# A change to a kernel

A Trainium2 kernel in raw Bass. Each change is traced through the code before it is run; then its result is given, and at the end why.

## The inputs

From the reference program:

~~~python
D_MODEL = 1024
BATCH = 1
SEQ = 256
DEPTH = 2
CTX_LEN = 256
GRID_W = 64
HEAD_DIM = 64
AXIS_DIM = HEAD_DIM // 2
ATTN_WIDTH = D_MODEL // 2
N_Q_HEADS = ATTN_WIDTH // HEAD_DIM
N_KV_HEADS = N_Q_HEADS // 4
KV_WIDTH = N_KV_HEADS * HEAD_DIM
FOURIER_WIDTH = D_MODEL // 4
FOURIER_GROUP = 64
N_FOURIER_GROUPS = FOURIER_WIDTH // FOURIER_GROUP
GMLP_WIDTH = D_MODEL // 4
GMLP_HEAD = 64
N_GMLP_HEADS = GMLP_WIDTH // GMLP_HEAD
CHUNK = 128
Q_BLOCK = 128
MIX_WIDTH = ATTN_WIDTH + FOURIER_WIDTH + GMLP_WIDTH
IN_WIDTH = ATTN_WIDTH + 2 * KV_WIDTH + FOURIER_WIDTH + 2 * GMLP_WIDTH
SPLITS = [ATTN_WIDTH, ATTN_WIDTH + KV_WIDTH, ATTN_WIDTH + 2 * KV_WIDTH,
          ATTN_WIDTH + 2 * KV_WIDTH + FOURIER_WIDTH,
          ATTN_WIDTH + 2 * KV_WIDTH + FOURIER_WIDTH + GMLP_WIDTH]
D_FF = 4 * D_MODEL
ROPE_THETA = 10000.0
EPS = 1e-6
MOBA_HEADS = 4
DIFF_HEADS = 4
DSA_HEADS = 4
DIFF_V_DIM = 2 * HEAD_DIM
IDX_HEADS = 8
IDX_DIM = 64
MOBA_BLOCK = 256
MOBA_TOPK = 3
def setup_inputs(seed=0):
    out = dict(first_inputs(seed))
    for name, value in second_inputs(seed + 1).items():
        if name != "x":
            out[name + "_2"] = value
    return out
def setup_inputs(seed=0):
    import zlib
    import numpy as np
    out = dict(_drawn_inputs(seed))
    spreads = {}
    factors = {'norm1_g': 5.821,
     'norm2_g': 3.144,
     'q_norm_g': 8.0,
     'k_norm_g': 8.0,
     'gmlp_v_g': 8.0,
     'b_spatial': 8.0,
     'q_norm_g_2': 11.096,
     'k_norm_g_2': 10.555,
     'diff_lambda_2': 3.998,
     'diff_subln_g_2': 8.0,
     'ffn_norm_g_2': 7.93}
    for name, (base, spread) in spreads.items():
        noise = np.random.default_rng([zlib.crc32(name.encode()), seed]).standard_normal(out[name].shape)
        drawn = base * np.exp(spread * noise) if base else spread * noise
        out[name] = __import__('jax').numpy.asarray(drawn.astype(out[name].dtype))
    for name, factor in factors.items():
        out[name] = (out[name] * factor).astype(out[name].dtype)
    return out
~~~

## The kernel

This version passes the check below. Parts that the changes do not touch are left out, as marked.

~~~python
from contextlib import ExitStack
import numpy as np
import concourse.bass as bass
from concourse import mybir
F32 = mybir.dt.float32
F32R = mybir.dt.float32r
BF16 = mybir.dt.bfloat16
ALU = mybir.AluOpType
ACT = mybir.ActivationFunctionType
AX = mybir.AxisListType
P = 128
D = 1024
KT = D // P
# ... lines 14 to 20 left out
RAW, SPLIT = 4, 4
BODY = 4
WIDE = KT // 2
CW = 256
# ... lines 25 to 32 left out
CONSTS = dict(ident=P, dft_n=TT * 2 * NT, dft_c=P, dft_s=P, cos1=TT * DH, sin1=TT * DH, cos2=TT * DH, sin2=TT * DH,
              mask=NT, sel=2)
def constant_table():
    t = {k: np.zeros((P, w), np.float32) for k, w in CONSTS.items()}
    t["ident"][:] = np.eye(P)
# ... lines 38 to 48 left out
    row, col = np.floor(pos / 64)[:, None] * inv, (pos % 64)[:, None] * inv
    inv2 = (np.float32(1.0) / (np.float32(10000.0) ** (np.arange(0, 64, 2, dtype=np.float32) / np.float32(64))))
    ang2 = pos[:, None] * inv2.astype(np.float32)
    for name, f, a in (("cos1", np.cos, 0), ("sin1", np.sin, 1), ("cos2", np.cos, 0), ("sin2", np.sin, 1)):
        parts = [row, row, col, col] if name[-1] == "1" else [ang2, ang2]
# ... lines 54 to 60 stand in the diff
        self.n, self.it, self.step, self.last = {}, None, {}, {}
    def __call__(self, name, k=0):
        v = self.n.get(name, 0) + k
        s = self.step.get(name, 0)
        return v + self.it * s if self.it is not None and s else v
    def static(self, name):
        return self.n.get(name, 0)
    def add(self, name, k=1):
        self.n[name] = self.n.get(name, 0) + k
    def begin(self, it, step):
        self.it, self.step, self.last = it, step, dict(self.n)
# ... lines 72 to 96 left out
def build(nc, A, consts, out, debug=None):
    top = ExitStack()
    with top:
        def sb(name, shape, dt=F32, stack=top):
            return stack.enter_context(nc.sbuf_tensor(name, shape, dt))
        def sem(name):
            return top.enter_context(nc.semaphore(name))
        residual = sb("residual", [P, KT, 2 * NT])
        act_hi = sb("act_hi", [P, KT, NT], F32R)
        act_lo = sb("act_lo", [P, KT, NT], F32R)
# ... lines 107 to 110 left out
        cols, at = {}, 0
# ... lines 112 to 114 left out
        ident, sel, mask = cols["ident"], cols["sel"], cols["mask"]
# ... lines 116 to 119 left out
        cond = sb("cond", [P, KT, P], F32R)
        k_t = sb("k_t", [P, NKV1, 2 * NT])
        v_rows = sb("v_rows", [P, 2 * TT, NKV1 * DH])
        mod = sb("mod", [P, 48, 2])
        mscale = sb("mscale", [P, 2, KT, 2])
        norm_g = sb("norm_g", [P, 2, KT])
# ... lines 126 to 128 left out
        norm2_g = sb("norm2_g", [P, 2, KT])
# ... lines 130 to 136 left out
        mask_b = sb("mask_b", [P, P], BF16)
        neg_max = sb("neg_max", [P, 64])
        total = sb("total", [P, 64])
        lam = sb("lam", [P, 8])
        best = sb("best", [P, 8])
# ... lines 142 to 148 stand in the diff
            kdup = sb("kdup", [P, TT, 2 * NKV1, DH], stack=s)
            probs1 = sb("probs1", [P, 4, 2 * NT], stack=s)
            probs_t1 = sb("probs_t1", [P, 3, 2 * TT, P], stack=s)
            four = sb("four", [P, 2, 2 * NT], stack=s)
            w_sp_t = sb("w_sp_t", [P, 4, P], stack=s)
            gates = sb("gates", [P, TT, 512], stack=s)
            gtmp = sb("gtmp", [P, TT, 512], stack=s)
            head_sq1 = sb("head_sq1", [P, 2, 512], stack=s)
            rope_a1 = sb("rope_a1", [P, 2, 512], stack=s)
            rope_b1 = sb("rope_b1", [P, 2, 512], stack=s)
            cos_g1 = sb("cos_g1", [P, 2, TT, DH], stack=s)
            sin_g1 = sb("sin_g1", [P, 2, TT, DH], stack=s)
        with ExitStack() as s:
            proj2 = sb("proj2", [P, TT, IN2], stack=s)
            pairs_t = sb("pairs_t", [P, 21, NT], stack=s)
            ikdup = sb("ikdup", [P, TT, 2, DH], stack=s)
            seen = sb("seen", [P, TT, NT], BF16, stack=s)
            relu_t = sb("relu_t", [P, 2, NT], stack=s)
            score = sb("score", [P, TT, NT], stack=s)
            diff_rows = sb("diff_rows", [P, TT, 4 * P], stack=s)
            diff_sq = sb("diff_sq", [P, 4 * P], stack=s)
            cos_g2 = sb("cos_g2", [P, 6, TT, DH], stack=s)
            sin_g2 = sb("sin_g2", [P, 6, TT, DH], stack=s)
            with ExitStack() as s2:
                head_sq2 = sb("head_sq2", [P, 2, 512], stack=s2)
                rope_a2 = sb("rope_a2", [P, 2, 512], stack=s2)
                rope_b2 = sb("rope_b2", [P, 2, 512], stack=s2)
            with ExitStack() as s2:
                probs2 = sb("probs2", [P, 6, NT], stack=s2)
                probs_t2 = sb("probs_t2", [P, 3, TT, P], stack=s2)
        with ExitStack() as s:
            hid_hi = sb("hid_hi", [P, FF1 // P, NT], F32R, stack=s)
            hid_lo = sb("hid_lo", [P, FF1 // P, NT], F32R, stack=s)
            fa = sb("fa", [P, 2, 2 * NT], stack=s)
            fb = sb("fb", [P, 2, 2 * NT], stack=s)
            wide = sb("wide", [P, KT, NT], stack=s)
        bank = [top.enter_context(nc.psum_tensor(f"bank{i}", [P, 512], F32)) for i in range(8)]
# ... lines 186 to 189 left out
        drained_act = sem("drained_act")
# ... lines 191 to 209 left out
        cond_in = sem("cond_in")
        params_in = sem("params_in")
        params2_in = sem("params2_in")
        preset = sem("preset")
# ... lines 214 to 221 stand in the diff
        rope_cos = sem("rope_cos")
        gates_ready = sem("gates_ready")
        tables_ready = sem("tables_ready")
        rows_ready = sem("rows_ready")
# ... lines 226 to 253 left out
        A_ = A
        TOTAL = [0]
        def program(ph):
            ph.load()
            ph.params(0)
            for l in range(DEPTH):
                ph.ada(l)
                ph.modulation(l)
# ... lines 262 to 292 left out
        class Phases:
# ... lines 294 to 306 left out
            def chunks(self, kind, count):
                self.n.add("chunks", count)
                if kind in ("rows1", "rows2", "ada"):
                    self.n.add("drained_act", count)
                if kind == "relu2":
                    self.n.add("drained_act", count)
# ... lines 313 to 316 left out
            def modulation(self, l): self.n.add("mod", 1)
# ... lines 318 to 320 left out
            def rows(self, plan, w, l):
                self.n.add("chunks", len(plan))
                self.n.add("drained_act", len(plan))
# ... lines 324 to 338 left out
            def finish(self): pass
# ... lines 340 to 427 left out
        class Sync(Phases):
            def load(self):
                super().load()
                self.e.dma_start(rows_in[:, 0:TT, :], A_["x"][0].rearrange("(t p) n -> p t n", p=P)).then_inc(inputs_in, 16)
                self.e.dma_start(rows_in[:, TT:, :], A_["ctx"][0].rearrange("(t p) n -> p t n", p=P)).then_inc(inputs_in, 16)
                self.e.dma_start(const[:], consts).then_inc(consts_in, 16)
            def chunk_loads(self, count, pieces, tail=0):
                e, n = self.e, self.n
                base = n.static("chunks")
                def body(j, at):
                    slot = (base + j) % RAW
                    if n.static("chunks") >= RAW:
                        e.wait_ge(lo_ready, n("halves", -2 * (RAW - 1)))
                    for dst, src in pieces(slot, j, at):
                        e.dma_start(dst, src).then_inc(raw_loaded[slot], 16)
# ... lines 443 to 455 left out
            def up(self, kind, count, w):
# ... lines 457 to 460 left out
                def pieces(slot, j, at):
                    dst = tiles(raw[:, slot, :], KT)
                    yield dst[:, :, 0:P], gate[:, :, bass.ds(at * P, P)]
                    yield dst[:, :, P:2 * P], up_[:, :, bass.ds(at * P, P)]
                self.chunk_loads(count, pieces)
            def rows(self, plan, w, l):
                src = w[l].rearrange("(k p) n -> p k n", p=P)
                def pieces(slot, j, at):
                    c = plan[j]
                    for h in range(2):
                        yield (tiles(raw[:, slot, :], KT)[:, 4 * h:4 * h + 4, 0:c["wd"]],
                               src[:, 4 * h:4 * h + 4, c["col"]:c["col"] + c["wd"]])
                self.chunk_loads(len(plan), pieces, len(plan))
            def down(self, kind, count, w, s, gate, norm_next):
                src = w["w"][w["l"]].rearrange("(c k p) n -> p c k n", p=P, k=2)
                last = w["w"][w["l"]].rearrange("(k p) n -> p k n", p=P)[:, 2 * count - KT:, :]
                def pieces(slot, j, at):
                    c = j - (count - WIDE)
                    for k in range(2):
                        if c < 0:
                            yield tiles(raw[:, slot, :], 2)[:, k, :], src[:, at, k, :]
                        else:
                            yield tiles(raw[:, slot, :], KT)[:, 4 * k:4 * k + 4, :], last[:, 4 * k:4 * k + 4, c * CW:(c + 1) * CW]
                self.chunk_loads(count, pieces, WIDE)
                self.n.add("residual", KT)
            def modulation(self, l):
                super().modulation(l)
            def finish(self):
                for i in range(2):
                    self.e.wait_ge(final_rows, 2 * TT * (i + 1))
                    self.e.dma_start(out[0].rearrange("(t p) n -> p t n", p=P)[:, :, i * 512:(i + 1) * 512],
                                     rows_in[:, 0:TT, i * 512:(i + 1) * 512]).then_inc(stored, 16)
                self.e.wait_ge(stored, 2 * 16)
        class Pool(Phases):
            def load(self):
                super().load()
                nc.gpsimd.memset(ones[:], 1.0).then_inc(preset, 1)
                nc.gpsimd.memset(neg_half[:], -0.5).then_inc(preset, 1)
                for i, name in enumerate(("c", "c_ctx")):
                    src = A_["c"][0] if name == "c" else A_["c_ctx"]
                    self.e.dma_start(cond_raw[:, 0, :, i], src.rearrange("(k p) -> p k", p=P), allow_slow_non_contiguous=True).then_inc(cond_in, 16)
                self.e.wait_ge(preset, 2)
            def ada(self, l):
                if l == 0:
# ... lines 505 to 511 stand in the diff
                if l:
                    e.wait_ge(residual_new, self.n("residual"))
                for i, k in enumerate(("norm1_g", "norm2_g")):
                    e.dma_start(norm_g[:, i, :], A_[k][l].rearrange("(k p) -> p k", p=P), allow_slow_non_contiguous=True).then_inc(params_in, 16)
                at = 0
                for k, w in (("q_norm_g", DH), ("k_norm_g", DH), ("gmlp_v_g", 256)):
                    e.dma_start(gains1[:, at:at + w], A_[k][l:l + 1, :].broadcast_to([P, w])).then_inc(params_in, 16)
                    at += w
                e.dma_start(w_sp[:], A_["w_spatial"][l].rearrange("h p q -> p h q")).then_inc(params_in, 16)
                e.dma_start(b_sp[:], A_["b_spatial"][l].rearrange("h p -> p h"), allow_slow_non_contiguous=True).then_inc(params_in, 16)
                super().params(l)
            def params2(self, l):
# ... lines 524 to 526 left out
                for i, k in enumerate(("attn_norm_g_2", "ffn_norm_g_2")):
                    e.dma_start(norm2_g[:, i, :], A_[k][l].rearrange("(k p) -> p k", p=P), allow_slow_non_contiguous=True).then_inc(params2_in, 16)
                for i, k in enumerate(("q_norm_g_2", "k_norm_g_2")):
                    e.dma_start(gains2[:, :, i, :], A_[k][l:l + 1].broadcast_to([P, 3, DH])).then_inc(params2_in, 16)
                e.dma_start(tiles(lam_in[:], 4), A_["diff_lambda_2"][l:l + 1].broadcast_to([P, 4, DH])).then_inc(params2_in, 16)
                e.dma_start(sub_g[:], A_["diff_subln_g_2"][l:l + 1, :].broadcast_to([P, P])).then_inc(params2_in, 16)
# ... lines 533 to 549 left out
            def rows(self, plan, w, l):
# ... lines 551 to 554 left out
                for j, c in enumerate(plan):
                    n.add("drained_act", 1)
                    h = c.get("heads")
                    if h:
                        e.wait_ge(drained_act, n("drained_act"))
# ... lines 560 to 562 left out
                        nc.gpsimd.tensor_tensor(heads_of(tiles(h["a"][:, r % 2, 0:TT * h["n"] * DH], TT)), x,
                                                h["cos"].unsqueeze(2).broadcast_to([P, TT, h["n"], DH]), ALU.mult).then_inc(rope_cos, 1)
# ... lines 565 to 584 left out
        class Scalar(Phases):
# ... lines 586 to 588 left out
            def order(self, ins):
                ins.then_inc(act_order, 1)
                self.n.add("act_order", 1)
                self.e.wait_ge(act_order, self.n("act_order"))
            def split(self, k, halves=(0, 1)):
                n, e = self.n, self.e
                c = n.static("chunks") + k
                e.wait_ge(raw_loaded[c % RAW], self.loaded(c, k))
                for h in halves:
                    if 2 * c + h >= SPLIT:
                        e.wait_ge(multiplied, n("halves", 2 * k + h + 1 - SPLIT))
                    nc.scalar.copy(w_hi[:, (2 * c + h) % SPLIT, :], raw[:, c % RAW, h * 1024:(h + 1) * 1024]).then_inc(hi_ready, 1)
            def loaded(self, c, k):
                v = 32 * (c // RAW + 1)
                s = self.n.step.get("chunks", 0)
                return v + self.n.it * (32 * (s // RAW)) if self.n.it is not None and s else v
            def stream(self, count, kind, drain, extra=None, tail=0, finish=None, early=False):
                n = self.n
                self.catch_up()
                def body(j, at):
                    if drain:
                        self.e.wait_ge(multiplied, n("halves", 2))
                        drain(j, at)
                    if n.static("chunks") + 2 < TOTAL[0]:
                        if j < count - 1:
                            self.split(2)
                        elif early:
                            self.split(2, (0,))
                    if finish:
                        finish(j, at)
                    n.add("chunks", 1)
                    n.add("halves", 2)
                run_chunks(self.e, n, count, dict(chunks=1, halves=2, **(extra or {})), body, max(tail, 1))
                self.behind = ((1,) if early else (0, 1)) if n.static("chunks") + 1 < TOTAL[0] else ()
# ... lines 623 to 626 left out
            def load(self):
                super().load()
                e = self.e
                e.wait_ge(cond_in, 32)
                nc.scalar.activation(cond_raw[:, 1, :, :], cond_raw[:, 0, :, :], ACT.Exp, scale=-1.0).then_inc(cond_exp, 1)
                self.split(0)
# ... lines 633 to 641 stand in the diff
                self.stream(24, "ada", drain, dict(drained_act=1))
            def up(self, kind, count, w):
                n, e = self.n, self.e
                if kind == "relu2":
                    def drain(j, at):
                        if j >= 2:
                            e.wait_ge(hidden, n("hidden", -1))
                        nc.scalar.activation(fa[:, j % 2, :], bank[j % 4][:], ACT.Relu).then_inc(drained_act, 1)
                        n.add("drained_act", 1)
                        n.add("hidden", 1)
                        e.wait_ge(drained_act, n("drained_act"))
                        e.wait_ge(preset, 2)
                        nc.scalar.activation(hid_hi[:, bass.ds(at * 2, 2), :], tiles(fa[:, j % 2, :], 2),
                                             ACT.Square).then_inc(squared, 1)
                    self.stream(count, kind, drain, dict(drained_act=1, hidden=1))
                else:
                    def drain(j, at):
# ... lines 659 to 661 left out
                        self.order(nc.scalar.activation(ex, bank[j % 4][:, 0:NT], ACT.Exp, scale=-1.0))
                        nc.scalar.add(ex, ex, 1.0).then_inc(gate_exp, 1)
                    def finish(j, at):
                        n.add("hidden", 1)
                        n.add("gated", 1)
                        e.wait_ge(gated, n("gated"))
                        e.wait_ge(preset, 2)
                        nc.scalar.copy(hid_hi[:, bass.ds(at, 1), :], tiles(fb[:, j % 2, 0:NT], 1)).then_inc(gate_hi, 1)
                    self.stream(count, kind, drain, dict(hidden=1, gated=1, act_order=1), finish=finish)
            def down(self, kind, count, w, s, gate, norm_next):
                n, e = self.n, self.e
                def finish(j, at):
                    if norm_next and j >= count - WIDE:
                        self.square(s, j - (count - WIDE), True)
                self.stream(count, kind, None, tail=WIDE, finish=finish, early=True)
                n.add("residual", KT)
# ... lines 678 to 683 left out
            def norm(self, s, b, which, summed):
# ... lines 685 to 692 left out
                for k in range(KT):
                    e.wait_ge(modulated, KT * n("norm") + k + 1)
# ... lines 695 to 702 left out
            def turn_out(self, dst, src, scale=None):
                n, e = self.n, self.e
                e.wait_ge(turned, n("turned", 1))
                if scale is None:
                    nc.scalar.copy(dst, src).then_inc(turned_out, 1)
# ... lines 708 to 710 left out
            def mix_out(self, b, k):
                nc.scalar.copy(act_hi[:, k:k + 2, :], tiles(b, 2)).then_inc(mix_hi, 1)
            def rows(self, plan, w, l):
# ... lines 714 to 717 left out
                def drain(j, at):
# ... lines 719 to 728 left out
                    if "v_kept" in c:
                        nc.scalar.copy(v_rows[:, c["v_kept"]:c["v_kept"] + TT, :], src[:, :, P:2 * P]).then_inc(v_kept, 1)
                        n.add("v_kept", 1)
                    nc.scalar.copy(proj[:, :, c["col"]:c["col"] + c["wd"]], src).then_inc(drained_act, 1)
                    n.add("drained_act", 1)
                def finish(j, at):
                    if j < len(plan) and "gelu" in plan[j]:
                        e.wait_ge(gelu_in, n("gelus", 1))
                        g = gtmp[:, :, 256 * plan[j]["gelu"]:256 * (plan[j]["gelu"] + 1)]
                        nc.scalar.activation(g, g, ACT.Tanh, scale=float(np.sqrt(2 / np.pi))).then_inc(gelu_tanh, 1)
                        n.add("gelus", 1)
                    if 0 <= j - 3 < len(roped):
                        h = roped[j - 3]
                        w_ = h["out"].shape[1]
                        self.turn_out(h["out"], tiles(bank[4 + (j - 3) % 2][:, 0:w_ * NT], w_), h["scale"])
                    if proj is proj2 and INDEX_AT <= j < INDEX_AT + 8:
                        for i in range(2 * (j - INDEX_AT), 2 * (j - INDEX_AT) + 2):
                            wd = (i // IH + 1) * P
                            e.wait_ge(logit_full, n("logits", 1))
                            if i >= 2:
                                e.wait_ge(logit_used, n("logits", -1))
                            nc.scalar.activation(relu_t[:, i % 2, 0:wd], bank[6 + i % 2][:, 0:wd], ACT.Relu).then_inc(logit_relu, 1)
                            n.add("logits", 1)
                self.stream(len(plan), "rows", drain, None, len(plan), finish)
# ... lines 753 to 755 left out
            def attention(self, items, probs, probs_t):
# ... lines 757 to 773 left out
                def out_(j):
                    done = items[j]["done"] if j >= 0 else None
                    if done and not isinstance(done[1], tuple):
                        e.wait_ge(mixed, i0 + j + 1)
                        self.mix_out(bank[done[0]][:], done[1])
                exps(0)
                exps(1)
                for j, it in enumerate(items):
# ... lines 782 to 786 left out
                    nc.scalar.copy(probs_t[:, j % 3, 0:w, :], tiles(bank[4 + j % 2][:, 0:w * P], w)).then_inc(prob_t, 1)
# ... lines 788 to 795 left out
            def fourier(self):
                n, e = self.n, self.e
                for i in range(2):
                    e.wait_ge(dft_full, 2 * n("fourier") + i + 1)
                    nc.scalar.copy(four[:, i, :], bank[i][:]).then_inc(dft_out, 1)
# ... lines 801 to 823 left out
            def finish(self):
                n, e = self.n, self.e
                for i in range(2):
                    for t in range(TT):
                        e.wait_ge(turned, n("turned", 1))
                        for q in range(2):
                            nc.scalar.copy(rows_in[:, t, i * 512 + q * 256:i * 512 + (q + 1) * 256],
                                           bank[i + 2 * t][:, q * 256:(q + 1) * 256]).then_inc(final_rows, 1)
                        n.add("turned", 1)
        class Vector(Phases):
            def order(self, ins):
                ins.then_inc(dve_order, 1)
                self.n.add("dve_order", 1)
                self.e.wait_ge(dve_order, self.n("dve_order"))
            def split(self, k, halves=(0, 1)):
                n, e = self.n, self.e
                c = n.static("chunks") + k
                for h in halves:
                    e.wait_ge(hi_ready, n("halves", 2 * k + h + 1))
                    slot = (2 * c + h) % SPLIT
                    nc.vector.tensor_tensor(w_lo[:, slot, :], raw[:, c % RAW, h * 1024:(h + 1) * 1024],
                                            w_hi[:, slot, :].bitcast(F32), ALU.subtract).then_inc(lo_ready, 1)
            def stream(self, count, drain, extra=None, tail=0, finish=None, early=False):
                n = self.n
                self.catch_up()
                def body(j, at):
                    if drain:
                        drain(j, at)
                    if n.static("chunks") + 2 < TOTAL[0]:
                        if j < count - 1:
                            self.split(2)
                        elif early:
                            self.split(2, (0,))
                    if finish:
                        finish(j, at)
                    n.add("chunks", 1)
                    n.add("halves", 2)
                run_chunks(self.e, n, count, dict(chunks=1, halves=2, **(extra or {})), body, max(tail, 1))
                self.behind = ((1,) if early else (0, 1)) if n.static("chunks") + 1 < TOTAL[0] else ()
# ... lines 863 to 866 left out
            def load(self):
                n, e = self.n, self.e
                for k in range(KT):
# ... lines 870 to 872 left out
                nc.vector.tensor_copy(ident_b[:], ident)
                nc.vector.tensor_copy(mask_b[:], causal(0))
                self.order(nc.vector.memset(cond[:].bitcast(mybir.dt.uint32), 0))
                e.wait_ge(cond_exp, 1)
                self.order(nc.vector.tensor_scalar(cond_raw[:, 1], cond_raw[:, 1], 1.0, None, ALU.add))
                self.order(nc.vector.reciprocal(cond_raw[:, 1], cond_raw[:, 1]))
                e.wait_ge(cond_in, 32)
                self.order(nc.vector.tensor_tensor(cond_raw[:, 2], cond_raw[:, 0], cond_raw[:, 1], ALU.mult))
                self.order(nc.vector.tensor_copy(cond[:, :, 0:2], cond_raw[:, 2]))
                nc.vector.tensor_tensor(cond[:, :, 2:4], cond_raw[:, 2], cond[:, :, 0:2].bitcast(F32),
                                        ALU.subtract).then_inc(cond_ready, 1)
# ... lines 884 to 895 stand in the diff
                    self.order(nc.vector.tensor_scalar(mscale[:, i], sc, 1.0, None, ALU.add))
                    self.order(nc.vector.tensor_tensor(mscale[:, i], mscale[:, i],
                                                       norm_g[:, i, :].unsqueeze(2).broadcast_to([P, KT, 2]), ALU.mult))
                n.add("mod", 1)
            def up(self, kind, count, w):
                n, e = self.n, self.e
                if kind == "relu2":
                    def drain(j, at):
                        e.wait_ge(drained_act, n("drained_act", 1))
                        self.order(nc.vector.tensor_tensor(fb[:, j % 2, :], fa[:, j % 2, :], fa[:, j % 2, :], ALU.mult))
                    def finish(j, at):
                        n.add("drained_act", 1)
                        n.add("hidden", 1)
                        e.wait_ge(squared, n("squared", 1))
                        n.add("squared", 1)
                        nc.vector.tensor_tensor(hid_lo[:, bass.ds(at * 2, 2), :], tiles(fb[:, j % 2, :], 2),
                                                hid_hi[:, bass.ds(at * 2, 2), :].bitcast(F32), ALU.subtract).then_inc(hidden, 1)
                    self.stream(count, drain, dict(drained_act=1, hidden=1, squared=1, dve_order=1), finish=finish)
                else:
                    def drain(j, at):
                        ex, b, f = fa[:, j % 2, 0:NT], bank[j % 4], fb[:, j % 2, 0:NT]
                        e.wait_ge(gate_exp, n("silus", 1))
                        self.order(nc.vector.reciprocal(ex, ex))
                        self.order(nc.vector.tensor_tensor(ex, b[:, 0:NT], ex, ALU.mult))
                        nc.vector.tensor_tensor(f, b[:, NT:2 * NT], ex, ALU.mult).then_inc(gated, 1)
                    def finish(j, at):
                        f = fb[:, j % 2, 0:NT]
                        n.add("silus", 1)
                        n.add("hidden", 1)
                        n.add("gated", 1)
                        e.wait_ge(gate_hi, n("silus"))
                        nc.vector.tensor_tensor(hid_lo[:, bass.ds(at, 1), :], tiles(f, 1),
                                                hid_hi[:, bass.ds(at, 1), :].bitcast(F32), ALU.subtract).then_inc(hidden, 1)
                    self.stream(count, drain, dict(silus=1, hidden=1, gated=1, dve_order=2), finish=finish)
            def down(self, kind, count, w, s, gate, norm_next):
                n, e = self.n, self.e
                def finish(j, at):
                    c = j - (count - WIDE)
                    if c < 0:
                        return
                    e.wait_ge(multiplied, n("halves", 2))
                    for d in (2 * c, 2 * c + 1):
                        x = residual[:, d, s * NT:(s + 1) * NT]
                        src = tiles(bank[4 + c][:], 2)[:, d % 2, :]
                        if gate is None:
                            nc.vector.tensor_tensor(x, src, x, ALU.add).then_inc(residual_new, 1)
                        else:
                            nc.vector.scalar_tensor_tensor(x, src, mod[:, gate + d, s:s + 1], x, ALU.mult, ALU.add).then_inc(residual_new, 1)
                self.stream(count, None, None, WIDE, finish, True)
                n.add("residual", KT)
            def norm(self, s, b, which, summed):
# ... lines 947 to 949 left out
                nc.vector.tensor_scalar(variance[:, 0:TT], bank[0][:, 0:TT], 1.0 / D, EPS, ALU.mult, ALU.add).then_inc(var_ready, 1)
# ... lines 951 to 956 left out
                def low(k):
                    e.wait_ge(norm_hi, KT * n("norm") + k + 1)
# ... lines 959 to 995 left out
            def rows(self, plan, w, l):
# ... lines 997 to 999 left out
                k0 = n.static("drained_act")
# ... lines 1001 to 1011 left out
                def first_half(j):
# ... lines 1013 to 1025 left out
                    e.wait_ge(drained_act, k0 + j + 1)
# ... lines 1027 to 1061 left out
                def gelu_a(c, j):
# ... lines 1063 to 1065 left out
                    e.wait_ge(drained_act, k0 + j + 1)
# ... lines 1067 to 1094 left out
                def finish(j, at):
                    if 0 <= j - 1 < len(roped):
                        second_half(j - 1)
                    if 0 < j <= len(plan) and "gelu" in plan[j - 1]:
                        gelu_b(plan[j - 1])
                    if len(plan) == 6 and j == 5:
                        gelu_c()
                    if not block2:
                        return
                    if j == 3:
                        self.order(nc.vector.tensor_scalar(proj2[:, :, IW:IW + IH], proj2[:, :, IW:IW + IH],
                                                           float(np.float32(IH ** -0.5)), None, ALU.mult))
                    if INDEX_AT <= j < INDEX_AT + 8:
                        for i in range(2 * (j - INDEX_AT), 2 * (j - INDEX_AT) + 2):
                            self.index_score(i)
                    if j >= SEARCH_AT:
                        for _ in range(2):
                            self.search(0)
                self.round = [0, 0]
                self.stream(len(plan), drain, None, len(plan), finish)
# ... lines 1115 to 1117 left out
                n.add("drained_act", len(plan))
# ... lines 1119 to 1141 left out
            def attention(self, items, probs, beside=None):
# ... lines 1143 to 1156 left out
                def out_(j):
                    done = items[j]["done"] if j >= 0 else None
                    if done and isinstance(done[1], tuple):
                        e.wait_ge(mixed, i0 + j + 1)
                        nc.vector.tensor_copy(diff_rows[:, done[1][1], :], bank[done[0]][:]).then_inc(diff_drained, 1)
                    elif done:
                        self.mix_out(bank[done[0]][:], done[1])
# ... lines 1164 to 1202 left out
            def params2(self, l):
# ... lines 1204 to 1213 left out
                self.order(nc.vector.tensor_scalar(lam[:, 4:5], lam[:, 4:5], init, None, ALU.add))
                self.order(nc.vector.tensor_scalar(sub_g[:], sub_g[:], 1.0 - init, None, ALU.mult))
            def attend2(self, l):
                n, e = self.n, self.e
                def norm_rows(t, part):
                    x = tiles(diff_rows[:, t, :], 4)
                    v = variance[:, 8 * t:8 * t + 4]
                    if part == 0:
                        e.wait_ge(diff_drained, TT * l + t + 1)
                        self.order(nc.vector.tensor_tensor(tiles(diff_sq[:], 4), x, x, ALU.mult))
                        self.order(nc.vector.tensor_reduce(v, tiles(diff_sq[:], 4), AX.X, ALU.add))
# ... lines 1225 to 1227 left out
                    self.order(nc.vector.tensor_tensor(x, x, rstd[:, 8 * t:8 * t + 4].unsqueeze(2).broadcast_to([P, 4, P]), ALU.mult))
                    nc.vector.tensor_tensor(x, x, sub_g[:].unsqueeze(1).broadcast_to([P, 4, P]), ALU.mult).then_inc(rows_ready, 1)
# ... lines 1230 to 1239 left out
        class Tensor(Phases):
            def three(self, o, w, x, first):
                for i, (a, b) in enumerate(((0, 0), (0, 1), (1, 0))):
                    ins = nc.tensor.matmul(o, w[a], x[b], start=first and i == 0, stop=True, skip_group_check=True)
                return ins
            def stream(self, count, multiply, free=None, extra=None, tail=0, after=None):
                n, e = self.n, self.e
                def body(j, at):
                    if free is not None and (j >= 4 or n.it is not None):
                        e.wait_ge(free[0], n(free[1], -3))
                    for h in range(2):
                        e.wait_ge(lo_ready, n("halves", h + 1))
                        slot = (2 * n.static("chunks") + h) % SPLIT
                        multiply(j, at, h, w_hi[:, slot, :], w_lo[:, slot, :]).then_inc(multiplied, 1)
                    n.add("chunks", 1)
                    n.add("halves", 2)
# ... lines 1256 to 1263 stand in the diff
            def load(self):
                n, e = self.n, self.e
                e.wait_ge(inputs_in, 32)
                e.wait_ge(consts_in, 16)
                e.wait_ge(preset, 2)
                for k in range(KT):
                    for t in range(2 * TT):
                        ins = nc.tensor.transpose(bank[k][:, t * P:(t + 1) * P], rows_in[:, t, k * P:(k + 1) * P], ident)
                    ins.then_inc(turned, 1)
                n.add("turned", 8)
# ... lines 1274 to 1295 stand in the diff
                    for k in range(4):
                        if j == 0:
                            e.wait_ge(norm_lo, KT * (n("norm") - 1) + 4 * h + k + 1)
                        x = [a[:, 4 * h + k, :] for a in (act_hi, act_lo)]
                        for t in range(2):
# ... lines 1301 to 1303 left out
                self.stream(count, multiply, (drained_act, "drained_act") if kind == "relu2" else (gated, "gated"))
                n.add("hidden", count)
            def down(self, kind, count, w, s, gate, norm_next):
                n, e = self.n, self.e
                src = (act_hi, act_lo) if kind == "mix" else (hid_hi, hid_lo)
                def multiply(j, at, h, hi, lo):
# ... lines 1310 to 1314 left out
                    if c < 0:
                        x = [a[:, bass.ds(at * 2 + h, 1), :] for a in src]
                        for d in range(KT):
# ... lines 1318 to 1320 left out
                    for k in range(4):
                        x = [a[:, 2 * count - KT + 4 * h + k, :] for a in src]
# ... lines 1323 to 1326 left out
                self.stream(count, multiply, tail=WIDE)
                n.add("residual", KT)
            def norm(self, s, b, which, summed):
                n, e = self.n, self.e
                for i, k in enumerate((0, KT - 2, KT - 1)):
# ... lines 1332 to 1335 left out
                    for t in range(TT):
                        ins = nc.tensor.matmul(bank[0][:, t:t + 1], wide[:, k, t * P:(t + 1) * P], ones[:, 0:1],
                                               start=i == 0 and t == 0, stop=True, skip_group_check=True)
# ... lines 1339 to 1343 left out
            def turn(self, b, srcs, wait=True):
# ... lines 1345 to 1347 left out
                for i, x in enumerate(srcs):
                    ins = nc.tensor.transpose(b[:, i * P:(i + 1) * P], x, ident)
                ins.then_inc(turned, 1)
                n.add("turned", 1)
            def rows(self, plan, w, l):
                n, e = self.n, self.e
                roped = [c["heads"] for c in plan if "heads" in c]
                def multiply(j, at, h, hi, lo):
                    wd = plan[j]["wd"]
                    for k in range(4):
                        if j == 0:
                            e.wait_ge(norm_lo, KT * (n("norm") - 1) + 4 * h + k + 1)
                        for t in range(TT):
                            x = [a[:, 4 * h + k, t * P:(t + 1) * P] for a in (act_hi, act_lo)]
# ... lines 1362 to 1368 stand in the diff
                        self.turn(bank[4 + (j - 2) % 2], roped[j - 2]["turn"])
                    if roped[0]["block"] == 2 and INDEX_AT <= j < INDEX_AT + 8:
                        for i in range(2 * (j - INDEX_AT), 2 * (j - INDEX_AT) + 2):
                            t, h = divmod(i, IH)
                            wd = (t + 1) * P
                            if i == 0:
                                e.wait_ge(turned_out, n("turned") - (j - 1) + 3)
                            if i >= 2:
                                e.wait_ge(logit_relu, n("logits", -1))
                            nc.tensor.matmul(bank[6 + i % 2][:, 0:wd], pair("iq", h, t * P, wd),
                                             pairs_t[DH * (h % 2):DH * (h % 2) + DH, PAIR["ik"], 0:wd], start=True, stop=True).then_inc(logit_full, 1)
# ... lines 1380 to 1386 stand in the diff
                first = [0]
                for it in items:
                    first.append(first[-1] + len(it["scores"]))
                slots = probs.shape[1]
                def score_(j):
                    if j >= len(items):
                        return
                    for i, (q, k, m) in enumerate(items[j]["scores"]):
# ... lines 1395 to 1401 left out
                        ins = nc.tensor.matmul(o, q, k, start=True, stop=m is None)
                        if m is not None:
# ... lines 1404 to 1475 left out
            def attend2(self, l):
                n, e = self.n, self.e
                e.wait_ge(turned_out, n("turned"))
                e.wait_ge(drained_act, n("drained_act"))
# ... lines 1480 to 1492 left out
            def finish(self):
                n, e = self.n, self.e
                for i in range(2):
                    e.wait_ge(residual_new, n("residual", 4 * (i - 1)))
                    for t in range(TT):
                        for k in range(4):
                            ins = nc.tensor.transpose(bank[i + 2 * t][:, k * P:(k + 1) * P],
                                                      residual[:, 4 * i + k, (FIN * NT) + t * P:(FIN * NT) + (t + 1) * P], ident)
                        ins.then_inc(turned, 1)
                        n.add("turned", 1)
# ... lines 1503 to 1537 left out
~~~

## The check

Each version is built for the chip and then run in the instruction-level simulator with its race detector on. The run must end, and the outputs must be finite and agree with the reference within bounds. A version can fail by a data race, a semaphore race, a deadlock, NaN or inf, wrong values, a read of memory that it has not written, or a refusal by the build. The simulator fills memory that was never written with NaN and refuses most reads of bytes that still belong to an earlier tile.

## Change 1, to the kernel above

~~~diff
--- before.py
+++ after.py
@@ -54,7 +54,7 @@
         v = [f(x) * (-1 if a and i % 2 == 0 else 1) for i, x in enumerate(parts)]
         t[name][:] = np.concatenate(v, 1).reshape(TT, P, DH).transpose(1, 0, 2).reshape(P, -1)
     t["mask"][:, P:] = np.where(np.arange(P)[None, :] <= np.arange(P)[:, None], 0, MASKED)
-    t["sel"][0:5] = [[1, 0], [0, 1], [1, 0], [0, 1], [1, 1]]
+    t["sel"][0:4] = [[1, 0], [0, 1], [1, 0], [0, 1]]
     return np.concatenate([t[k] for k in CONSTS], 1).astype(np.float32)
 class Tally:
     def __init__(self):
@@ -142,7 +142,8 @@
         with ExitStack() as s:
             rows_in = sb("rows_in", [P, 2 * TT, D], stack=s)
             cond_raw = sb("cond_raw", [P, 4, KT, 2], stack=s)
-            mod_rows = sb("mod_rows", [5, 6 * D], stack=s)
+            mod_rows = sb("mod_rows", [4, 4, CW], stack=s)
+            bias_rows = sb("bias_rows", [6 * KT, P], stack=s)
         with ExitStack() as s:
             proj1 = sb("proj1", [P, TT, IN1], stack=s)
             q_t = sb("q_t", [P, NQ1 // 2, NT], stack=s)
@@ -214,8 +215,9 @@
         cond_exp = sem("cond_exp")
         cond_hi = sem("cond_hi")
         cond_ready = sem("cond_ready")
-        mod_full = sem("mod_full")
-        mod_ready = sem("mod_ready")
+        mod_turned = sem("mod_turned")
+        mod_out = sem("mod_out")
+        bias_turned = sem("bias_turned")
         turned = sem("turned")
         turned_out = sem("turned_out")
         head_squares = sem("head_squares")
@@ -505,7 +507,7 @@
                     self.e.wait_ge(turned_out, 8)
                 else:
                     self.e.wait_ge(residual_new, self.n("residual"))
-                self.e.dma_start(mod_rows[4:5, :], A_["b_ada"][l:l + 1, :]).then_inc(params_in, 16)
+                self.e.dma_start(bias_rows[:], A_["b_ada"][l].rearrange("(j p) -> j p", p=P)).then_inc(params_in, 16)
                 super().ada(l)
             def params(self, l):
                 e = self.e
@@ -633,9 +635,7 @@
                 self.split(1)
             def ada(self, l):
                 def drain(j, at):
-                    b = bank[j % 4]
-                    self.e.wait_ge(preset, 2)
-                    nc.scalar.copy(mod_rows[0:4, bass.ds(at * CW, CW)], b[0:4, 0:CW]).then_inc(drained_act, 1)
+                    nc.scalar.copy(mod_rows[:, j % 4, :], bank[j % 4][0:4, 0:CW]).then_inc(drained_act, 1)
                     self.n.add("drained_act", 1)
                 if l == 0:
                     self.e.wait_ge(turned_out, 8)
@@ -884,12 +884,24 @@
                 self.split(0)
                 self.split(1)
             def ada(self, l):
-                self.stream(24, None)
-                self.n.add("drained_act", 24)
+                n, e = self.n, self.e
+                def out_(j, at, turned_):
+                    e.wait_ge(mod_turned, turned_)
+                    nc.vector.tensor_copy(mod[:, bass.ds(2 * at, 2), :],
+                                          bank[4 + j % 4][:, 0:4].rearrange("p (j s) -> p j s", s=2)).then_inc(mod_out, 1)
+                def finish(j, at):
+                    if j >= 2:
+                        out_(j - 2, at - 2, n("adas", -1))
+                    n.add("adas", 1)
+                self.stream(24, None, dict(adas=1), finish=finish)
+                for j in (22, 23):
+                    out_(j, j, n("adas", j - 23))
+                n.add("drained_act", 24)
             def modulation(self, l):
                 n, e = self.n, self.e
-                e.wait_ge(mod_full, l + 1)
-                self.order(nc.vector.tensor_copy(mod[:], bank[4][:, 0:96].rearrange("p (j s) -> p j s", s=2)))
+                e.wait_ge(bias_turned, l + 1)
+                e.wait_ge(mod_out, n("adas"))
+                self.order(nc.vector.tensor_tensor(mod[:], mod[:], bank[3][:, 0:6 * KT].unsqueeze(2).broadcast_to([P, 6 * KT, 2]), ALU.add))
                 e.wait_ge(params_in, params_until("params", l))
                 for i in range(2):
                     sc = mod[:, 8 + 24 * i:16 + 24 * i, :]
@@ -1256,8 +1268,8 @@
                     if free is not None:
                         n.add(free[1], 1)
                     if after:
-                        after(j)
-                per = dict(chunks=1, halves=2)
+                        after(j, at)
+                per = dict(chunks=1, halves=2, **(extra or {}))
                 if free is not None:
                     per[free[1]] = 1
                 run_chunks(e, n, count, per, body, tail, 4 if free is not None else 1)
@@ -1274,22 +1286,30 @@
                 e.wait_ge(turned_out, 8)
                 e.wait_ge(cond_ready, 1)
             def ada(self, l):
+                n, e = self.n, self.e
                 def multiply(j, at, h, hi, lo):
                     for k in range(4):
                         for i, w in enumerate((hi, lo)):
                             ins = nc.tensor.matmul(bank[j % 4][:, 0:CW], cond[:, 4 * h + k, :], tiles(w, 4)[:, k, :],
                                                    start=h == 0 and k == 0 and i == 0, stop=True, skip_group_check=True)
                     return ins
-                self.stream(24, multiply, (drained_act, "drained_act"))
-            def modulation(self, l):
-                n, e = self.n, self.e
-                e.wait_ge(drained_act, n("drained_act"))
+                def turn_rows(slot, lag, copied):
+                    e.wait_ge(drained_act, n("drained_act", -lag))
+                    if copied is not None:
+                        e.wait_ge(mod_out, copied)
+                    for i in range(2):
+                        ins = nc.tensor.matmul(bank[4 + slot][:, 2 * i:2 * i + 2], mod_rows[:, slot, i * P:(i + 1) * P],
+                                               sel[0:4, :], start=True, stop=True, skip_group_check=True)
+                    ins.then_inc(mod_turned, 1)
+                def after(j, at):
+                    if j >= 2:
+                        turn_rows((j - 2) % 4, 2, n("adas", -3) if j >= 4 else None)
+                    n.add("adas", 1)
+                self.stream(24, multiply, (drained_act, "drained_act"), dict(adas=1), after=after)
+                turn_rows(22 % 4, 1, n("adas", -4))
+                turn_rows(23 % 4, 0, n("adas", -4))
                 e.wait_ge(params_in, params_until("bias", l))
-                for j in range(48):
-                    ins = nc.tensor.matmul(bank[4][:, 2 * j:2 * j + 2], mod_rows[0:5, j * P:(j + 1) * P], sel[0:5, :],
-                                           start=True, stop=True)
-                ins.then_inc(mod_full, 1)
-                n.add("mod", 1)
+                nc.tensor.transpose(bank[3][:, 0:6 * KT], bias_rows[:], ident[0:6 * KT, 0:6 * KT]).then_inc(bias_turned, 1)
             def up(self, kind, count, w):
                 n, e = self.n, self.e
                 def multiply(j, at, h, hi, lo):
@@ -1362,7 +1382,7 @@
                             ins = self.three(tiles(bank[j % 4][:], TT)[:, t, 0:wd], x,
                                              [tiles(v, 4)[:, k, 0:wd] for v in (hi, lo)], h == 0 and k == 0 and t == 0)
                     return ins
-                def after(j):
+                def after(j, at):
                     if 0 <= j - 2 < len(roped):
                         e.wait_ge(rows_ready, n("rows", 1))
                         n.add("rows", 1)
@@ -1380,7 +1400,7 @@
                             n.add("logits", 1)
                 self.stream(len(plan), multiply, (drained_act, "drained_act"), tail=len(plan), after=after)
                 for j in range(len(plan), len(roped) + 2):
-                    after(j)
+                    after(j, j)
             def attention(self, items, probs, probs_t):
                 n, e = self.n, self.e
                 s0, i0 = n.static("scores"), n.static("items")
~~~

### Trace

1. Hunks in order.
- `sel` loses row 4.
- `mod_rows` becomes `[4, 4, CW]`; `bias_rows` `[48, 128]` is new.
- `mod_full` and `mod_ready` go; `mod_turned`, `mod_out` and `bias_turned` arrive.
- Pool's bias DMA now targets `bias_rows`.
- Scalar's ada drain writes slot `j % 4` and drops a `preset` wait.
- Vector copies each chunk from bank `4 + j % 4` into `mod`, then adds the bias from bank 3.
- Tensor's `after` takes `at`, and `extra` enters `per`.
- Tensor's ada does two small matmuls per chunk plus one transpose; its `modulation` override is removed.
- The rows `after` calls take two arguments.

2. `sel`. `cond` columns 0:2 hold the high parts and 2:4 the low parts, so each ada row set is hi s0, hi s1, lo s0, lo s1. Rows `[1,0],[0,1],[1,0],[0,1]` sum hi and lo per s. The fifth row carried the bias, which now enters by a separate add. The arithmetic is equivalent.

3. Space. Per partition, `mod_rows` falls from 24576 to 4096 bytes, and `bias_rows` adds 512. This stack shrinks, so no sum is needed.

4. Overlays. `rows_in` takes 16384 bytes and `cond_raw` 256, so within the stack `mod_rows` is at 16640..20736 and `bias_rows` at 20736..21248. Both lie inside the old `mod_rows` span, but `bias_rows` now touches partitions 0..47. Does the layer 1 DMA overwrite live `hid_hi` data? Pool waits `residual_new` at `n("residual")`. Vector increments that only after `e.wait_ge(multiplied, n("halves", 2))` on the last down chunks, so Tensor's reads of `hid_hi` have ended. Scalar's first layer 1 write of `mod_rows` waits `multiplied` for ada chunk 0, later still on Tensor's queue. At layer 0 neither buffer overlaps `rows_in`.

5. Bias count. `params_until("bias", l)` must still match. One DMA with 16 replaces one DMA with 16, in the same place. The source view is 48 rows of 128. Tensor waits for it before the transpose.

6. Scalar drain WAR. Chunk 4 writes slot 0. Tensor reads slot 0 for chunk 0 in `after(2)`. Scalar's stream first waits `multiplied` for chunk 4, whose matmuls stand behind `after(2)` and `after(3)`. The Trainium skill's tensor engine page says that matmuls start and complete in program order, so the read is over. Middle trip: chunk 13 writes slot 1, read for chunk 9 in `after(11)`; the same order closes it. Last: chunk 23 writes slot 3, used by chunk 19, turned in `after(21)`.

7. The dropped `preset` wait. Does it protect anything? The new copy reads bank and writes `mod_rows`, neither filled by Pool's memsets. Tensor's load waits `preset` before its transposes. The remaining Scalar `preset` waits stand before outputs with register offsets, and this output is now static.

8. Tensor `turn_rows`, reading. `n.add(free[1], 1)` precedes `after`. At j=2, `drained_act` is 3 and lag 2 waits for 1, so chunk 0 is drained. At j=12 it waits for 11, chunk 10. After the stream, lag 1 waits for 23 (chunk 22) and lag 0 for 24 (chunk 23). Each value covers the slot read.

9. Tensor `turn_rows`, PSUM reuse. At j=4 slot 2 waits `mod_out` 1; the slot has no earlier ada user. At j=6 slot 0 waits for 3, chunks 0..2 copied, while chunk 0 was needed. At j=12 slot 2 waits for 9, while chunk 6 needs 7. The two final turns wait for 20; they need 19 and 20. Layer 1 adds 24 to each value and to the semaphores.

10. First uses of banks 4..7 in each layer. At layer 0 Tensor waits `turned_out` 8 at load's end. At layer 1 with j=2, bank 4 may still be under a down read by Vector. Chunk 2's `lo_ready` comes from Vector's ada body 0, behind every down read on that FIFO, and Tensor has waited for it. Bank 5 at j=3 and later ones follow the same way.

11. Vector counts. `finish(2)` waits `n("adas", -1)` = 1, chunk 0 turned. `finish(12)` waits 11, chunk 10. `finish(23)` waits 22, chunk 21. The tail uses `n("adas", -1)` = 23 and `n("adas", 0)` = 24. Destinations are pairs 0:2, 20:22 and finally 46:48. The bank columns are 2i+s, matching `(j s)`.

12. Does the wait ring close into a deadlock? Tensor `after(12)` waits for the copy of chunk 8, in Vector `finish(10)`. That needs chunk 8 turned in `after(10)`, already issued. Vector's preceding `split(2)` there makes chunk 12, already consumed by Tensor. At the end Tensor waits for the copy of chunk 19, in `finish(21)`, after `after(21)`. Scalar drains 22 and 23 from completed multiplies. The ring is open.

13. Peeled trips. `run_chunks` is left out. If Vector's loop started at j=1, the Python test `if j >= 2` would drop copies on later trips. Scalar's relu2 drain uses the same `j >= 2` test with the same default argument, which suggests two peeled trips, but does not prove it. Tensor passes 4, so its `j >= 4` test fits. For Tensor 24 chunks with steps of 4 keep `(j - 2) % 4` right. The parse of `at - 2` in `bass.ds` also rests on unseen handling.

14. `mod` written earlier than before. Layer 1 copies now begin during ada. Printed readers are Vector's bias add, gated down and `mscale`; any Scalar or Pool norm reader belongs to a norm whose result was consumed before the last residual. No live reader is visible.

15. Bias add. The transpose writes bank 3 columns 0:48 after the wait for 24 drains, so Scalar's read of chunk 23 in bank 3 has ended. Input `[48,128]` with a 48x48 identity gives `[128,48]`. Vector waits `bias_turned` l+1 and `mod_out` 24(l+1), then adds with one PSUM input, legal. Rows chunk 3 rewrites bank 3 only after `norm_lo`, which Vector issues after modulation.

16. Matmul form. K=4, M=128, N=2 in fp32, both operands at partition 0. The second `start=True` clears bits, not data, per the Trainium skill's PSUM page, and nothing accumulates there.

17. Removed override. Tensor now inherits `def modulation(self, l): self.n.add("mod", 1)`, the same tally. The rows `after(j, at)` ignores `at`, and both callers pass two arguments.

18. Weighing. No fault was found in printed lines. The riskiest new access is the reuse of `mod_rows` slots, closed by `self.e.wait_ge(multiplied, n("halves", 2))`. The main residue is Vector's peeling in the unseen `run_chunks`; were it 1, the wait on `mod_out` would hang. The forecast is a pass.

Verdict before the run: it passes the check (chance of passing: 82 in 100).

### Result

The version passed the check.

## Why change 1 passed

A near version failed with a data race:

~~~text
PsumBankConflict: PSUM bank conflict (core 0): DVE READ(bank4) and the earlier PE WRITE(bank4) both use PSUM bank 4, partitions 0-31, and nothing orders them: the earlier instruction is PE instruction #100 and engine DVE is only synchronized with PE instructions through #82.
Prior Instruction I-8296 :  PE Matmult out=[dt.float32@bank4_set+6:[[512, 128], [1, 2]]] in=[dt.float32@const_set+2176:[[2178, 4], [1, 2]], dt.float32@mod_rows_set+384:[[1024, 4], [1, 128]]] start_tensor_calc=True stop_tensor_calc=True tile_size=(32, 128) tile_position=(0, 0)  update:S[mod_turned]++1
[cut]
~~~

From that version to this one:

~~~diff
--- before.py
+++ after.py
@@ -889,5 +889,5 @@
                     e.wait_ge(mod_turned, turned_)
                     nc.vector.tensor_copy(mod[:, bass.ds(2 * at, 2), :],
-                                          bank[4][:, 4 * (j % 4):4 * (j % 4) + 4].rearrange("p (j s) -> p j s", s=2)).then_inc(mod_out, 1)
+                                          bank[4 + j % 4][:, 0:4].rearrange("p (j s) -> p j s", s=2)).then_inc(mod_out, 1)
                 def finish(j, at):
                     if j >= 2:
@@ -902,5 +902,5 @@
                 e.wait_ge(bias_turned, l + 1)
                 e.wait_ge(mod_out, n("adas"))
-                self.order(nc.vector.tensor_tensor(mod[:], mod[:], bank[5][:, 0:6 * KT].unsqueeze(2).broadcast_to([P, 6 * KT, 2]), ALU.add))
+                self.order(nc.vector.tensor_tensor(mod[:], mod[:], bank[3][:, 0:6 * KT].unsqueeze(2).broadcast_to([P, 6 * KT, 2]), ALU.add))
                 e.wait_ge(params_in, params_until("params", l))
                 for i in range(2):
@@ -1299,5 +1299,5 @@
                         e.wait_ge(mod_out, copied)
                     for i in range(2):
-                        ins = nc.tensor.matmul(bank[4][:, 4 * slot + 2 * i:4 * slot + 2 * i + 2], mod_rows[:, slot, i * P:(i + 1) * P],
+                        ins = nc.tensor.matmul(bank[4 + slot][:, 2 * i:2 * i + 2], mod_rows[:, slot, i * P:(i + 1) * P],
                                                sel[0:4, :], start=True, stop=True, skip_group_check=True)
                     ins.then_inc(mod_turned, 1)
@@ -1310,5 +1310,5 @@
                 turn_rows(23 % 4, 0, n("adas", -4))
                 e.wait_ge(params_in, params_until("bias", l))
-                nc.tensor.transpose(bank[5][:, 0:6 * KT], bias_rows[:], ident[0:6 * KT, 0:6 * KT]).then_inc(bias_turned, 1)
+                nc.tensor.transpose(bank[3][:, 0:6 * KT], bias_rows[:], ident[0:6 * KT, 0:6 * KT]).then_inc(bias_turned, 1)
             def up(self, kind, count, w):
                 n, e = self.n, self.e
~~~

The weak point is the ada pipeline, where Tensor turns one chunk while Vector copies an earlier one. `after(3)` writes chunk 1 with no `mod_out` wait, since that wait needs `j >= 4`, and Vector may then be copying chunk 0. Only the bank choice keeps them apart: `bank[4 + slot][:, 2 * i:2 * i + 2]` puts chunk 1 in bank 5, while the copy reads bank 4. Reuse of one bank is ordered by `mod_turned` one way and by `mod_out` the other.

The near version put all slots in `bank[4]` at columns `4 * slot`. The message's write is at column 6 and reads `mod_rows` at 384, which is slot 1, `i` = 1. If the count starts at one and covers transposes and matmuls only, #100 is 32 + 4·16 + 4, the end of chunk 1's turn. #82 is 32 + 3·16 + 2, the end of chunk 0's. So the read is likely chunk 0's copy, in disjoint columns.

The deciding rule is in the message and on the PSUM page: two engines may not use one bank and quadrant together, whatever the columns.

The bias moved too. In `bank[5]` its transpose would follow only 20 copies, while chunk 21's copy reads bank 5 (not run). In `bank[3]`, the 24 drains order it.

On a chip. No chip run of this version is shown, and a pass in the simulator leaves that open.

The trace in hindsight. The forecast was right. Steps 9 and 11 carry the order within one bank, but the near version had the same waits and failed, so they do not decide the pass alone. Reuse waits for 1, 3 and 9 copies at j = 4, 6 and 12, then 20 twice, and the copies wait for 1, 11, 22, 23 and 24 turns. All of these recount correctly. Step 15 closes the bias bank. 

Step 18 names `mod_rows` slot reuse as the riskiest access. The near run points instead at neighbouring slots in PSUM, which the trace keeps apart by bank without stating the bank rule.

Step 13 rested on the left-out `run_chunks`, and step 14 on unseen readers of `mod`. The pass settles the peeling and `at - 2` doubts, and shows no race on `mod` in the simulator.

To carry over. When a change lets Tensor fill one small PSUM slot while Vector drains another, check that slots not ordered by a semaphore lie in different banks. Disjoint columns of one bank are not enough, and a single result placed nearby needs the same check.
